# Transformer layer: linear and latent attention, gated feed-forward blocks in split precision

A Trainium2 kernel in Tile, and a series of changes to it. Each change is traced through the code, then its result is given.

The kernel runs a transformer layer whose large products use a high and a low float32r part of each operand, summed in PSUM. The feed-forward blocks replace eight block products by seven (`SEVEN`): `load7` brings weight blocks into four "wr" slots, `sums7` forms three of their sums in "ws" tiles and the fourth in place, `split7` makes the two parts in five "w" slots, and `seven` issues the matmuls. Hidden results go to DRAM and come back through `feed`, window by window, as operands in "x" and "xb" tiles. `_InOrder` keeps the tensor, vector, scalar and gpsimd instructions issued through it in program order. Tile supplies the semaphores between engines and DMAs and the waits for slots.

## The inputs

The reference program's inputs, by name, type and shape:

~~~text
x: float32 [1, 1024, 1024]
p: float32 [1, 1, 1024, 256]
ffn1_norm: float32 [1, 1024]
ffn1_w_in: float32 [1, 1024, 5632]
ffn1_w_out: float32 [1, 2816, 1024]
mix_norm: float32 [1, 1024]
mix_w_in: float32 [1, 1024, 6872]
gla_alpha_w: float32 [1, 16, 512]
gla_alpha_b: float32 [1, 512]
gla_out_norm: float32 [1, 1024]
gla_w_out: float32 [1, 1024, 1024]
ckv_norm: float32 [1, 128]
dsa_w_out: float32 [1, 1024, 1024]
rel_bias: float32 [32, 8]
mix_w_out: float32 [1, 1024, 1024]
ffn2_norm: float32 [1, 1024]
ffn2_w_in: float32 [1, 1024, 5632]
ffn2_w_out: float32 [1, 2816, 1024]
ple_norm: float32 [1, 1024]
ple_w_gate: float32 [1, 1024, 1024]
ple_w_proj: float32 [1, 256, 1024]
final_norm: float32 [1024]
~~~

## The kernel

This version passes the check below. Parts that the changes do not touch are left out, as marked.

~~~python
import collections
import math
from contextlib import ExitStack
import numpy as np
import concourse.bass as bass
import concourse.tile as tile
from concourse import mybir
F32 = mybir.dt.float32
FR = mybir.dt.float32r
U8 = mybir.dt.uint8
I32 = mybir.dt.int32
AF = mybir.ActivationFunctionType
ALU = mybir.AluOpType
AX = mybir.AxisListType
NOSYNC = mybir.DependencyInfo(mybir.DependencyClass.NoSync, mybir.DependencyReason.DATA)
PSUM = bass.MemoryType.PSUM
DRAM = bass.MemoryType.DRAM
P = 128
T = 1024
KD = 8
NF = 22
KP = KD // 2
FP = NF // 2
WINDOWS = ((0, 4), (4, 8), (8, 11))
ORDER = (0, 1, 2, 3, 4, 5, 6, 7)
AHEAD = 4
EPS = 1e-6
TOPK_PACE = 7.0
LAT_SHARE = 0.99
H = 4
LEVELS = (1, 2, 4, 8, 16, 32, 64)
AH = 8
SCALE = 128.0 ** -0.5
LOW31 = 2 ** 31 - 1
TINY = 2.0 ** -126
SIGNED = 6
TOPK_ROUND = 5.0
FUTURE = -2.0e38
NEG = -1.0e30
SEVEN = (1, 5, 6, 3, 7, 2, 4)
BLOCKS = ((1, 1), (1, 2), (2, 1), (2, 2))
BANK = {1: 0, 6: 0, 7: 0, 4: 0, 5: 1, 3: 1, 2: 2}
G1, GM, G2, GP, GF, GO = (8 * i for i in range(6))
GAB, GCK, NG = 48, 52, 53
MISC, IQ, DKV, GQ, GK, GV, DQ, GR, GT = 0, 1, 5, 6, 10, 14, 22, 30, 38
def F(ap):
    return ap.bitcast(F32)
class Layer:
    def __init__(self, tc, a):
        self.tc, self.nc, self.a = tc, tc.nc, a
        self.pe = None
        self.te, self.ve, self.ac, self.pl = (_InOrder(tc, getattr(tc.nc, e)) for e in ("tensor", "vector", "scalar", "gpsimd"))
    def pool(self, name, bufs=1, side=None, space=None):
        kw = {}
        if space is not None:
            kw["space"] = space
        if space is not DRAM:
            kw["reuse_waits"] = "tile"
        if side is not None:
            kw["side"] = side
        cm = self.tc.tile_pool(name=name, bufs=bufs, **kw)
        return cm
    def unit(self, pool, tag, name, dtype=F32, bufs=None, shape=(P, T)):
        kw = {} if bufs is None else {"bufs": bufs}
        return pool.tile(list(shape), dtype, tag=tag, name=name, **kw)
    def banks(self, **tags):
        if self.pe is not None:
            self.pe.close()
        self.pe = ExitStack()
        self.pp = self.pe.enter_context(self.pool("ps" + "".join(tags), space=PSUM))
        self.tags = tags
        self.turn = {"d": 0, "s": 0}
    def psum(self, shape, dtype, tag=None, name=None):
        if tag in self.tags:
            return self.pp.tile(shape, dtype, tag=tag, name=name, bufs=self.tags[tag])
        more = {"d": "e", "s": "t"}[tag]
        own = {"d": 2, "s": 1}[tag]
        n = own + self.tags.get(more, 0)
        i = self.turn[tag]
        self.turn[tag] = (i + 1) % n
        if i < own:
            return self.pg.tile(shape, dtype, tag=tag, name=name, bufs=own)
        return self.pp.tile(shape, dtype, tag=more, name=name, bufs=self.tags[more])
    def raw(self, src, kt, small=None):
        if small is not None:
            raw = small.tile([P, kt * P], F32, tag="m", name="wr")
        else:
            raw = self.wp.tile([P, kt * P], F32, tag="wr", name="wr", bufs=4)
        self.nc.sync.dma_start(raw, src)
        return raw
    def weight(self, src, kt, small=None, ac=None, eng=None, raw=None):
        nc = self.nc
        if raw is None:
            raw = self.raw(src, kt, small)
        if small is not None:
            wh, wl = (small.tile([P, kt * P], FR, tag="m", name=n) for n in ("wh", "wl"))
        else:
            wh, wl = (self.wp.tile([P, kt * P], FR, tag="w", name=n, bufs=5) for n in ("wh", "wl"))
        (ac or nc.scalar).activation(wh, raw, AF.Copy)
        (eng or self.weng).tensor_tensor(wl, raw, F(wh), op=ALU.subtract)
        return wh, wl
    def dense(self, src, kt, xs, w=None, halves=(0, 1), te=None, mid=None, order=None):
        te = te or self.nc.tensor
        wh, wl = w or self.weight(src, kt)
        ps = {h: self.psum([P, 512], F32, tag="d", name="pd") for h in halves}
        for i, k in enumerate(order or range(kt)):
            self.column(te, ps, (wh, wl), k, xs[k], i == 0, i == kt - 1)
            if mid is not None and i == kt - 3:
                next(mid, None)
        return [(slice(h * 512, h * 512 + 512), ps[h]) for h in halves]
    def column(self, te, ps, w, k, x, first, last):
        (wh, wl), (xh, xl) = w, x
        ks = slice(k * P, (k + 1) * P)
        for ww, moving in ((wh, (xh, xl)), (wl, (xh,))):
            for h in ps:
                for v in moving:
                    te.matmul(ps[h], ww[:, ks], v[:, h * 512:h * 512 + 512],
                              start=first and ww is wh and v is xh, stop=last and ww is wl)
    def split(self, src, pool, tag, gain=None, ac=None, eng=None):
        ac, eng = ac or self.nc.scalar, eng or self.nc.vector
        xh = pool.tile([P, T], FR, tag=tag, name="xh")
        xl = pool.tile([P, T], FR, tag=tag, name="xl")
        if gain is None:
            ac.activation(xh, src, AF.Copy)
            eng.tensor_tensor(xl, src, F(xh), op=ALU.subtract)
        else:
            g = self.gains[:, gain:gain + 1]
            ac.activation(xh, src, AF.Copy, scale=g)
            eng.scalar_tensor_tensor(xl, src, g, F(xh), op0=ALU.mult, op1=ALU.subtract)
        return xh, xl
    def rfactor(self, ss, n, out, direct=True, c0=0, c1=8):
        for _ in self.rsteps(ss, n, out, self.nc.tensor, direct, c0, c1):
            pass
    def rsteps(self, ss, n, out, te, direct=True, c0=0, c1=8):
        nc = self.nc
        nb = c1 - c0
        r = self.rp.tile([P, 8], F32, tag="r8", name="r8", bufs=2)[:, :nb]
# ... lines 138 to 155 left out
        rt = self.rp.tile([P, P], F32, tag="rt", name="rt", bufs=1)
        nc.vector.tensor_copy(rt[:nb, :], pt[:nb, :P])
        row = self.dr.tile([nb, P], F32, name="d_r")
        nc.sync.dma_start(row, rt[:nb, :])
        w = row[:, :]
        nc.sync.dma_start(out[:, c0 * P:c1 * P], bass.AP(w.tensor, w.offset, [[0, P], [1, nb * P]]))
    def products(self, a, w, plain):
        jobs = [_Job(a[w + "i"][f], KP, f < plain) for f in range(NF)]
        for wi, (k0, k1) in enumerate(WINDOWS):
            jobs += [_Job(a[f"{w}o{wi}"][n], k1 - k0) for n in range(KP)]
        return jobs
    def start(self, jobs):
        self.jobs = jobs
        self.loaded, self.ready, self.todo = 0, [], collections.defaultdict(list)
        self.next = (0, 0)
        self.load7()
    def load7(self):
        if self.loaded < len(self.jobs):
            j = self.jobs[self.loaded]
            self.loaded += 1
            for r, row in enumerate(((2, 1), (1, 1))):
                t = self.wp.tile([P, 1024], F32, tag="wr", name="wr", bufs=4)
                self.nc.sync.dma_start(t[:, :2 * j.n], j.src[r])
                for c in range(2):
                    j.blk[row[0], c + 1] = t[:, c * j.n:(c + 1) * j.n]
            j.w = {1: j.blk[1, 1], 2: j.blk[1, 2], 4: j.blk[2, 2], 7: j.blk[2, 1]}
    def sums7(self, job, step, eng=None):
        if job >= len(self.jobs):
            return
        j = self.jobs[job]
        p, x, y, op = (
            (5, (2, 1), (2, 2), ALU.add), (6, 5, (1, 1), ALU.subtract),
            (3, (1, 2), 6, ALU.subtract), (7, (1, 1), (2, 1), ALU.subtract))[step]
        x, y = (j.blk[v] if isinstance(v, tuple) else j.w[v] for v in (x, y))
        if p != 7:
            j.w[p] = self.wsp.tile([P, 512], F32, tag="ws", name="ws")[:, :j.n]
        (eng or self.pl).tensor_tensor(j.w[p], x, y, op=op)
    def headrest(self, src, n):
        w = self.wp.tile([P, 2, 512], FR, tag="w", name="w", bufs=5)
        self.ac.activation(w[:, 0, :n], src, AF.Copy)
        self.ve.tensor_tensor(w[:, 1, :n], src, F(w[:, 0, :n]), op=ALU.subtract)
        return w
    def split7(self):
        job, q = self.next
        if job < len(self.jobs):
            j = self.jobs[job]
            self.ready.append(self.headrest(j.blk[BLOCKS[q]] if j.plain else j.w[SEVEN[q]], j.n))
            self.next = (job, q + 1) if q < (3 if j.plain else 6) else (job + 1, 0)
    def seven(self, job):
        j, ps = self.jobs[job], {}
        for q, p in enumerate(SEVEN):
            at = BANK[p]
            new = at not in ps
            if new:
                ps[at] = self.psum([P, 512], F32, tag="d", name="pd")
            w = self.ready.pop(0)
            for i in range(j.n // P):
                x = j.ops[p][i]
                for ww, half in ((0, 0), (0, 1), (1, 0)):
                    self.te.matmul(ps[at], w[:, ww, i * P:(i + 1) * P], x[:, half * 512:half * 512 + 512],
                                   start=new and i == 0 and ww == 0 and half == 0,
                                   stop=(i + 1) * P == j.n and ww == 1, skip_group_check=True)
            j.done(p, ps[at])
            self.split7()
            step = q - 3 if job == 0 else q
            if 0 <= step < 4:
                self.sums7(job + 1, step, self.ve if job in self.crowded else None)
            if step == 3:
                self.load7()
            for f in self.todo.pop((job, q), []):
                f()
            yield q
    def later(self, job, q, f):
        self.todo[job + q // 7, q % 7].append(f)
    def head(self, src, pool, tag, gain=None):
        o = pool.tile([P, T], FR, tag=tag, name="xo")
        if gain is None:
            self.ac.activation(o[:, :512], src, AF.Copy)
        else:
            self.ac.activation(o[:, :512], src, AF.Copy, scale=gain)
        return o
    def rest(self, o, src, gain=None):
        if gain is None:
            self.ve.tensor_tensor(o[:, 512:], src, F(o[:, :512]), op=ALU.subtract)
        else:
            self.ve.scalar_tensor_tensor(o[:, 512:], src, gain, F(o[:, :512]), op0=ALU.mult, op1=ALU.subtract)
    def part(self, src, pool, tag):
        o = self.head(src, pool, tag)
        self.rest(o, src)
        return o
    def ffn(self, x, square, R, rs, gain2, d, keep, pool, hp, xa, follow, beside=None):
        nc = self.nc
        plain = sum(j.plain for j in self.jobs)
        lo, hi = slice(0, 512), slice(512, 1024)
        self.crowded = [NF + w * KP - i for w in range(len(WINDOWS)) for i in (1, 0)]
        place = x.place
        def m(name="m"):
            return pool.tile([P, 512], F32, tag="m", name=name)
        if plain:
            for _ in range(4):
                self.split7()
            for j in range(KD):
                x.tile(j)
            for j in range(KD):
                square(j, x.hs[j])
            self.split7()
            self.split7()
            self.load7()
            x.sums(5)
            x.scaled()
            self.split7()
            self.split7()
            self.load7()
        ops = [{p: [None] * (k1 - k0) for p in SEVEN} for k0, k1 in WINDOWS]
        H = [None] * KD
        hid, ts, sp = d["hid"], d["ts"], d["sp"]
        def apart(p, j):
            return p in (5, 6) and j < FP - 1
        def source(p, j):
            t, h = {1: (hid[2 * j], lo), 2: (hid[2 * j + 1], lo), 3: (hid[2 * j + 1], hi), 5: (ts[2 * j], lo),
                    4: (ts[2 * j], hi), 6: (ts[2 * j + 1], lo), 7: (ts[2 * j + 1], hi)}[p]
            return t[:, h]
        def dues(wi):
            k0, k1 = WINDOWS[wi]
            split = [not apart(p, j) for p in SEVEN for j in range(k0, k1)]
            n = sum(split)
            return [sum(sum(split[:c + 1]) <= min(n, -(-n * t // 12)) for c in range(len(split))) for t in range(14)]
        def feed(wi):
            k0, k1 = WINDOWS[wi]
            todo = [(p, i) for p in SEVEN for i in range(k1 - k0)]
            n, asked = len(todo), []
            def ask():
                while todo and len(asked) < 6:
                    p, i = todo.pop(0)
                    t = None
                    if not apart(p, k0 + i):
                        t = m("b")
                        nc.sync.dma_start(t, source(p, k0 + i))
                    asked.append((t, p, i))
            ask()
            yield 0
            for c in range(n):
                ask()
                t, p, i = asked.pop(0)
                if t is None:
                    pl, tag = place(p)
                    ops[wi][p][i] = o = pl.tile([P, T], FR, tag=tag, name="xo")
                    nc.sync.dma_start(F(o), sp[2 * (k0 + i) + p - 5])
                else:
                    ops[wi][p][i] = self.part(t, *place(p))
                yield c + 1
        def bring(n):
            for j in (2 * n, 2 * n + 1):
                H[j] = hp.tile([P, T], F32, tag="h", name="hr")
                nc.sync.dma_start(H[j], (keep or self.a["xT"])[j])
        us = {}
        def sums(f):
            b1, b2 = us.pop(f - 1), us.pop(f)
            def store(p, src):
                if apart(p, f // 2):
                    xh, xl = (pool.tile([P, 512], FR, tag="m", name="m") for _ in range(2))
                    self.ac.activation(xh, src, AF.Copy)
                    self.ve.tensor_tensor(xl, src, F(xh), op=ALU.subtract)
                    for h, t in ((lo, xh), (hi, xl)):
                        nc.sync.dma_start(sp[2 * (f // 2) + p - 5][:, h], F(t))
            ta, tb = (hp.tile([P, T], F32, tag="h", name="ts") for _ in range(2))
            self.later(f + 1, 2, lambda: (
                self.ve.tensor_tensor(ta[:, lo], b1[:, hi], b1[:, lo], op=ALU.subtract),
                self.pl.tensor_tensor(tb[:, hi], b2[:, hi], b1[:, hi], op=ALU.subtract)))
            part = hi if apart(5, f // 2) else slice(0, T)
            self.later(f + 1, 3, lambda: store(5, ta[:, lo]))
            self.later(f + 1, 4, lambda: self.ve.tensor_tensor(tb[:, lo], b2[:, hi], ta[:, lo], op=ALU.subtract))
            self.later(f + 1, 5, lambda: (
                self.pl.tensor_tensor(ta[:, hi], b2[:, lo], tb[:, lo], op=ALU.subtract), store(6, tb[:, lo]),
                nc.sync.dma_start(ts[f - 1][:, part], ta[:, part]), nc.sync.dma_start(ts[f][:, part], tb[:, part])))
        def hidden(f):
            g = pool.tile([P, T], F32, tag="t", name="g")
            u = us[f] = (hp if f or plain else pool).tile([P, T], F32, tag="h" if f or plain else "t", name="u")
            tt = self.ve.tensor_tensor
            def times_r(t, h):
                (self.ve if f in self.crowded else self.pl).tensor_tensor(t, t, R[:, h], op=ALU.mult)
            def final(A):
                self.ve.scalar_tensor_tensor(u[:, lo], A, 0.5, g[:, lo], op0=ALU.mult, op1=ALU.mult)
                nc.sync.dma_start(hid[f], u)
                if f % 2:
                    sums(f)
            def done(p, ps):
                if p in (1, 5, 6):
                    t, h = {1: (g, lo), 5: (u, hi), 6: (g, hi)}[p]
                    self.ac.activation(t[:, h], ps, AF.Copy)
                elif p == 7:
                    tt(u[:, hi], u[:, hi], ps, op=ALU.add)
                    self.ac.activation(g[:, hi], g[:, hi], AF.Silu)
                    times_r(g[:, hi], hi)
                elif p == 4:
                    self.ve.scalar_tensor_tensor(u[:, hi], u[:, hi], 0.5, g[:, hi], op0=ALU.mult, op1=ALU.mult)
                    self.ac.activation(g[:, lo], g[:, lo], AF.Silu)
                    times_r(g[:, lo], lo)
                    self.later(f + 1, 1, lambda: final(ps))
                else:
                    h = lo if p == 2 else hi
                    tt(g[:, h], g[:, h], ps, op=ALU.add)
                    tt(g[:, h], g[:, h], R[:, h], op=ALU.mult)
            def first(p, ps):
                if p == 3:
                    held.append(ps)
                    return
                if p == 7:
                    next(rs, None)
                    done(3, held.pop())
                done(p, ps)
            held = []
            return done if f or plain else first
        def added(n, begin):
            def done(p, ps):
                i, h = {1: (0, lo), 5: (1, hi), 6: (0, hi), 3: (0, hi), 7: (1, hi), 2: (0, lo), 4: (1, lo)}[p]
                if begin and p == 1:
                    for x in (2 * n, 2 * n + 1):
                        H[x] = hp.tile([P, T], F32, tag="h", name="hr")
                t = H[2 * n + i][:, h]
                if begin and p in (1, 5, 6, 4):
                    self.ac.activation(t, ps, AF.Copy)
                else:
                    self.ve.tensor_tensor(t, t, ps, op=ALU.add)
            return done
        def late(x, h):
            t = m()
            nc.sync.dma_start(t, (keep or self.a["xT"])[x][:, h])
            self.later(NF + 2, 2 * x + (h is hi), lambda: self.ve.tensor_tensor(H[x][:, h], H[x][:, h], t, op=ALU.add))
# ... lines 385 to 390 left out
        pps, ws = [], []
        def matmuls(f, kp, i, a, h, first, last):
            w, o, ps = ws[f][2 * a + i], x.alone[2 * kp + i, h], pps[f][a, h]
            ks = slice(kp * P, (kp + 1) * P)
            for ww, v in ((0, 0), (0, 512), (1, 0)):
                self.te.matmul(ps, w[:, ww, ks], o[:, v:v + 512], start=first and ww == 0 and v == 0,
                               stop=last and ww == 1)
        def evacuate(f):
            g = pool.tile([P, T], F32, tag="t", name="g")
            u = us[f] = (pool.tile([P, T], F32, tag="t", name="u") if f + 1 < plain else
                         hp.tile([P, T], F32, tag="h", name="u"))
            for a, t in enumerate((g, u)):
                for h in (lo, hi):
                    self.ve.tensor_tensor(t[:, h], pps[f][a, h.start], R[:, h], op=ALU.mult)
            self.ac.activation(g, g, AF.Silu)
            self.ve.scalar_tensor_tensor(u, u, 0.5, g, op0=ALU.mult, op1=ALU.mult)
            nc.sync.dma_start(hid[f], u)
            if f % 2:
                sums(f)
        if plain:
# ... lines 411 to 419 left out
            for a, h in ((0, 0), (0, 512), (1, 0), (1, 512)):
# ... lines 421 to 428 left out
                for kp in range(KP):
                    for i in range(2):
                        matmuls(1, kp, i, a, h, kp == 0 and i == 0, kp == KP - 1 and i == 1)
            self.sums7(plain, 0, self.ve)
            self.split7()
            self.sums7(plain, 1, self.ve)
            self.sums7(plain, 2, self.ve)
            self.split7()
            self.split7()
            x.sums(7)
            self.sums7(plain, 3, self.ve)
            self.split7()
            self.later(plain, 1, lambda: evacuate(1))
            self.later(plain, 0, lambda: x.sums(4))
            for q in (1, 2):
                self.later(plain, q, lambda q=q: x.rests(4, (2 * q - 2, 2 * q - 1)))
        else:
            end = KD - 1
            self.later(0, 0, lambda: (x.tile(end, (0,)), x.bare(7, (KP - 1,))))
            self.later(0, 1, lambda: (x.heads(7), x.rests(7), x.tile(end, (1,))))
            self.later(0, 2, lambda: (next(rs), x.bare(4, (KP - 1,)), x.heads(4)))
            self.later(0, 3, lambda: x.rests(4))
        feeds, made, turn = None, 0, 0
        follow, raws, xn = list(follow), [], None
        for job in range(plain, len(self.jobs)):
            if job < NF:
                self.jobs[job].done = hidden(job)
            out = job - NF
            last = job == len(self.jobs) - 1
            if out + 1 in (0, KP, 2 * KP):
                wi = (out + 1) // KP
                made, turn = 0, 0
                total, freed = 7 * (WINDOWS[wi][1] - WINDOWS[wi][0]), self.jobs[job].n // P
                due = dues(wi)
            if out == 2 * KP:
                square, Rn, rsn = self.squares(pool)
                xn = [None] * KD
            def take(*js):
                for j in js:
                    xn[j] = self.split(H[j], xa, "x", gain2 + j, self.ac, self.ve)
            for q in self.seven(job):
                if feeds is not None and out + 1 not in (-1, KP - 1, 2 * KP - 1):
                    turn += 1
                    while made < min(total, due[turn], freed * turn):
                        made = next(feeds)
                    if made == total:
                        feeds = None
                if out + 2 in (0, KP, 2 * KP) and q == 5:
                    feeds = feed((out + 2) // KP)
                    next(feeds)
                if 0 <= out < KP - 1 and q == 2:
                    bring(out + 1)
                if out == 1 and q in (3, 5):
                    for h in (lo, hi):
                        late(q // 4, h)
                if out > 2 * KP and q in (2, 4):
                    j = 2 * (out - 2 * KP - 1) + (q == 4)
                    square(j, H[j])
                    if j < 2:
                        take(j)
# ... lines 489 to 499 left out
    def squares(self, tpool):
        ss = self.unit(self.rp, "ss", "ss", bufs=1)
        R = self.unit(self.rp, "R", "R", bufs=1)
        def square(j, h, tpool=tpool):
            if j == 0:
                self.ac.activation(ss, h, AF.Square)
            else:
                sq = self.unit(tpool, "t", "sq")
                self.ac.activation(sq, h, AF.Square)
                self.ve.tensor_tensor(ss, ss, sq, op=ALU.add)
        return square, R, self.rsteps(ss, T, R, self.te)
    def run(self):
        tc, nc, a = self.tc, self.nc, self.a
# ... lines 513 to 515 left out
        self.pg = es.enter_context(self.pool("psg", space=PSUM))
        self.dr = dr = es.enter_context(self.pool("dr", space=DRAM))
        self.weng = nc.vector
        d = {}
        for nm, n in (("h", 8), ("q", 4), ("k", 4), ("v", 8), ("sgr", 8), ("dq", 8), ("gate", 16),
                      ("og", 16), ("od", 16), ("hid", NF), ("h2", KD)):
            d[nm] = [dr.tile([P, T], F32, name=f"d_{nm}{i}") for i in range(n)]
        d["sp"] = [dr.tile([P, T], F32, name=f"d_sp{i}") for i in range(2 * (FP - 1))]
        d["ts"] = [dr.tile([P, T], F32, name=f"d_ts{i}") for i in range(NF)]
        d["dkv"] = dr.tile([P, T], F32, name="d_dkv")
        d["bias"] = dr.tile([P, AH, 256], F32, name="d_bias")
        d["rel"] = dr.tile([AH, 384], F32, name="d_rel")
# ... lines 528 to 530 left out
        ex = ExitStack()
        xp = ex.enter_context(self.pool("x", bufs=16, side="right"))
        ef = ExitStack()
        hp = _Tagged(ef.enter_context(self.pool("h1")), {"h": 8})
        fp = self.wsp = _Tagged(ef.enter_context(self.pool("f1")), {"xb": 12, "t": 3, "m": 7, "ws": 3})
        self.gains = cp.tile([P, NG], F32, name="gains")
        nc.sync.dma_start(self.gains, a["gains"])
        self.first = []
        self.start(self.products(a, "w1", 2))
        hs = []
        for j in range(KD):
# ... lines 542 to 545 left out
        self.ident = cp.tile([P, P], F32, name="ident")
        nc.sync.dma_start(self.ident, a["consts"][:, 0:128])
        self.ones = cp.tile([P, P], F32, name="ones")
        nc.vector.memset(self.ones, 1.0)
        self.mhalf = cp.tile([P, 16], F32, name="mhalf")
# ... lines 551 to 573 left out
        ex = ExitStack()
        xp = ex.enter_context(self.pool("x2", bufs=16, side="right"))
        ey = ExitStack()
        yp = ey.enter_context(self.pool("y", bufs=16))
        hp = _Tagged(ey.enter_context(self.pool("h2")), {"h": 8})
        em = ExitStack()
        mg = _Tagged(em.enter_context(self.pool("mg")), {"t": 3})
        hs = [None] * KD
        fp = None
        x = _Operands(self, hs, G2, False, lambda p: (yp, "x") if p in (1, 2, 3, 5) else (fp, "xb"))
        square, R, rs = self.squares(mg)
        self.wsp = _Halves(mg)
        def begin():
            self.start(self.products(a, "w2", 0))
            for i in (0, 1, 3, 2):
                self.sums7(0, i, self.ve)
        last = self.mixer_out(d, mg, xp, yp, hp, x, square, begin)
        for _ in range(3):
            self.split7()
        em.close()
        ex.close()
        ef = ExitStack()
        fp = self.wsp = _Tagged(ef.enter_context(self.pool("f2")), {"xb": 12, "t": 3, "m": 7, "ws": 3})
        self.load7()
        x.heads(6, range(KP - 1))
        last()
        x.bare(6, (KP - 1,))
        x.heads(6, (KP - 1,))
        x.rests(6)
        square(KD - 1, hs[KD - 1], fp)
        pxs = []
        def embedding():
            for j in range(2):
                pj = self.unit(fp, "t", "pj")
                nc.sync.dma_start(pj, a["pT"][j])
                pxs.append(self.split(pj, fp, "xb"))
        hs, xs, R, rs = self.ffn(x, square, R, rs, GP, d, d["h2"], fp, hp, yp, (a["wpg"][0], a["wpg"][1]), embedding)
        ss = self.unit(fp, "xb", "ss")
        Rf = self.unit(fp, "xb", "Rf")
        for half in range(2):
            cs = slice(half * 512, half * 512 + 512)
            def gate(n):
                return self.dense(a["wpg"][n], KD, xs, halves=(half,))[0][1]
            def proj(n, te=None):
                return self.dense(None, 2, pxs, w=self.weight(a["wpp"][n], 2, fp), halves=(half,), te=te)[0][1]
            done = []
            if half == 0:
                ws = [self.first.pop(0) for _ in range(2)]
                pgs = [{0: self.psum([P, 512], F32, tag="d", name="pd")} for _ in ws]
# ... lines 623 to 675 left out
    def mixer_in(self, xs, R, d, mk, mv):
# ... lines 677 to 679 left out
        cm = mk.tile([P, P], F32, name="cm")
        nc.sync.dma_start(cm, a["consts"][:, 256:384])
        self.m1 = mk.tile([P, 256], F32, name="m1")
# ... lines 683 to 687 left out
        def proj(i, **kw):
            return self.dense(wm[i], KD, xs, **kw)
# ... lines 690 to 693 left out
        self.misc = misc = mi.tile([P, T], F32, name="misc")
        for hs, pm in first[0]:
            nc.vector.tensor_tensor(misc[:, hs], pm, R[:, hs], op=ALU.mult)
        zero = mv.tile([P, T], F32, tag="ev", name="zero", bufs=2)
        nc.vector.memset(zero, 0.0)
        kst = mx.tile([P, T], FR, name="kst")
        kz0 = mx.tile([P, T], FR, name="kz0")
        kz1 = mx.tile([P, T], FR, name="kz1")
        klo = mx.tile([P, T], FR, tag="rl", name="klo", bufs=2)
# ... lines 703 to 710 left out
        iw = mx.tile([P, 8, 8], F32, name="iw")
        sc = [None, None] + [mk.tile([P, (b + 1) * P], F32, name=f"sc{b}") for b in range(2, 8)]
        self.sc = sc
        def index_query(n):
            q = mv.tile([P, T], F32, tag="ev", name="iq", bufs=2)
            for hs, pq in proj(IQ + n) if n else first[1]:
                nc.vector.tensor_tensor(q[:, hs], pq, R[:, hs], op=ALU.mult)
            qh = [mx.tile([P, T], FR, tag="qh", name="qh", bufs=4) for _ in range(2)]
            ql = mx.tile([P, T], FR, tag="ql", name="ql", bufs=2)
# ... lines 720 to 726 left out
        def index_score(n, qh, ql):
            for b in range(2, 8):
                nk = (b + 1) * P
                bs = slice(b * P, (b + 1) * P)
                for i in range(2):
# ... lines 732 to 740 left out
                    r = mx.tile([P, T], F32, tag="rl", name="relu", bufs=2)
# ... lines 742 to 759 left out
        dkv = mv.tile([P, T], F32, tag="ev", name="dkv", bufs=2)
# ... lines 761 to 787 left out
    def topk(self, sc, cm, mv):
# ... lines 789 to 791 left out
        def small(name, dtype=F32):
            return mv.tile([P, 6], dtype, name=f"k_{name}")
# ... lines 794 to 796 left out
        junk = [mv.tile([P, T], U8, name=f"k_junk{i}") for i in range(2)]
# ... lines 798 to 818 left out
        def update(bit, signed):
            c = slice(SIGNED - 2, 6) if signed else slice(0, SIGNED - 2)
            ve.tensor_tensor(t[:, c], s[:, c], thr[:, c], op=ALU.is_ge)
            ve.tensor_scalar(inc[:, c], t[:, c], -2.0 ** 31 if bit == 31 else 2.0 ** bit, None, op0=ALU.mult)
            ve.tensor_tensor(key[:, c], key[:, c], inc[:, c], op=ALU.bitwise_or)
            if bit == 31:
                ve.tensor_scalar(flip[:, c], key[:, c], 31, None, op0=ALU.arith_shift_right)
                ve.tensor_scalar(flip[:, c], flip[:, c], LOW31, None, op0=ALU.bitwise_xor)
                ve.tensor_scalar(flip[:, c], flip[:, c], LOW31 if signed else -2 ** 31, None,
                                 op0=ALU.bitwise_and if signed else ALU.bitwise_or)
# ... lines 829 to 864 left out
        for b in bl:
            n, c = (b + 1) * P, slice(b - 2, b - 1)
            le = junk[:, :n]
            eq, cum = (mv.tile([P, T], F32, tag="ev", name=nm, bufs=2)[:, :n] for nm in ("eq", "cum"))
# ... lines 869 to 876 left out
    def project(self, todo, xs, R, mv):
        nc = self.nc
        for w, dst, kind in todo:
            z = mv.tile([P, T], F32, tag="ev", name="z", bufs=2)
# ... lines 881 to 889 left out
    def gla(self, d, gp):
        nc, a = self.nc, self.a
        c8 = "p (c t) -> p c t"
        lm = gp.tile([P, len(LEVELS), 64], U8, name="lm")
        lf = gp.tile([P, len(LEVELS) * 64], F32, tag="A", name="lf", bufs=1)
        nc.sync.dma_start(lf, a["consts"][:, 1024:])
        nc.vector.tensor_copy(lm, lf.rearrange("p (l t) -> p l t", t=64))
        aw = gp.tile([P, H * P], F32, name="aw")
        nc.sync.dma_start(aw, a["alpha_w"])
        BUFS = {"e": 3, "X": 2, "o": 2}
        def u(tag, shape=(P, T), dtype=F32):
            return gp.tile(list(shape), dtype, tag=tag, name=f"g_{tag}", bufs=BUFS.get(tag, 1))
        def quarters(n=P):
            for g in range(2):
                yield slice(g * 4, g * 4 + 4), self.psum([P, 4, n], F32, tag="s", name="pq"), range(4 * g, 4 * g + 4)
        for h in range(H):
# ... lines 906 to 923 left out
            V = u("V", shape=(P, 8, 256))
# ... lines 925 to 932 left out
            A = u("A", shape=(P, 8, P))
# ... lines 934 to 939 left out
            for li, m in enumerate(LEVELS):
                nn = T // (2 * m)
                v3 = lambda t: t.rearrange("p (n j) -> p n j", j=2 * m)
                E, X = u("e"), u("X")
# ... lines 944 to 962 left out
            dec = gp.tile([P, 8], F32, tag="dec", name="dec", bufs=2)
# ... lines 964 to 978 left out
            S = u("S", shape=(P, 8, 256))
# ... lines 980 to 1023 left out
    def latent(self, d, mk, at):
        nc, a = self.nc, self.a
        BUFS = {"l": 5, "pt": 4, "q": 4, "ct": 2}
        def u(tag, shape=(P, T), dtype=F32):
            return at.tile(list(shape), dtype, tag=tag, name=f"a_{tag}", bufs=BUFS.get(tag, 1))
# ... lines 1029 to 1032 left out
        J = u("l")[:, :P]
# ... lines 1034 to 1039 left out
        X = u("pt", shape=(P, 4, 256))
# ... lines 1041 to 1060 left out
        ckh = at.tile([P, 8, P], FR, name="ckh")
        ckl = at.tile([P, 8, P], FR, name="ckl")
# ... lines 1063 to 1071 left out
        for pair in range(AH // 2):
            qs = []
            bias = at.tile([P, 2, 256], F32, tag="bias", name="bias", bufs=2)
# ... lines 1075 to 1079 left out
            for b in range(8):
# ... lines 1081 to 1084 left out
                for i in range(2):
# ... lines 1086 to 1095 left out
                    nm = at.tile([P, 256], F32, tag="nm", name="nm", bufs=4)
# ... lines 1097 to 1100 left out
                    st = at.tile([P, 6], F32, tag="st", name="st", bufs=4)
# ... lines 1102 to 1143 left out
                oh = at.tile([P, 256], FR, tag="oh", name="oh", bufs=2)
                ol = at.tile([P, 256], FR, tag="ol", name="ol", bufs=2)
                nc.scalar.activation(oh, pv[:, :256], AF.Copy)
                nc.vector.tensor_tensor(ol, pv[:, :256], F(oh), op=ALU.subtract)
                for i in range(2):
                    j = 2 * pair + i
# ... lines 1150 to 1152 left out
    def reload(self, src, pool):
        nc = self.nc
        xs = []
        for j in range(KD):
            xh = pool.tile([P, T], FR, tag="x", name="xh")
            xl = pool.tile([P, T], FR, tag="x", name="xl")
            nc.sync.dma_start(F(xh), src[2 * j])
            nc.sync.dma_start(F(xl), src[2 * j + 1])
            xs.append((xh, xl))
        return xs
    def mixer_out(self, d, mg, xp, yp, hp, x, square, begin):
        nc, a = self.nc, self.a
        xs, ys, hs = [], [], x.hs
        ogs = self.reload(d["og"], xp)
        for n in range(KD):
            g = mg.tile([P, T], F32, tag="t", name="g")
            nc.sync.dma_start(g, d["gate"][n])
            y = hp.tile([P, T], F32, tag="h", name=f"y{n}")
            for h_, py in self.dense(a["wgo"][n], KD, ogs):
                nc.vector.tensor_tensor(y[:, h_], py, g[:, h_], op=ALU.mult)
            ys.append(y)
        ods = self.reload(d["od"], yp)
        for n in range(KD):
            g = mg.tile([P, T], F32, tag="t", name="g")
            nc.sync.dma_start(g, d["gate"][8 + n])
            y = ys[n]
            for h_, py in self.dense(a["wdo"][n], KD, ods):
                nc.vector.tensor_tensor(g[:, h_], py, g[:, h_], op=ALU.mult)
            nc.gpsimd.tensor_tensor(y, y, g, op=ALU.add)
            xs.append(self.split(y, xp, "x"))
        w = raws = None
        for n in range(KD):
            if n == KD - 2:
                raws = [self.raw(a["wmo"][i], KD) for i in (n, n + 1)]
                begin()
                w = self.weight(None, KD, raw=raws[0])
            h = hs[n] = hp.tile([P, T], F32, tag="h", name=f"hm{n}")
            nc.sync.dma_start(h, d["h"][n])
            pss = self.dense(a["wmo"][n], KD, xs, w=w)
            if n == KD - 2:
                w = self.weight(None, KD, raw=raws[1])
                self.split7()
            def add(n=n, h=h, pss=pss):
                for h_, py in pss:
                    self.ve.tensor_tensor(h[:, h_], py, h[:, h_], op=ALU.add)
                nc.sync.dma_start(d["h2"][n], h)
            if n == KD - 1:
                return add
            add()
            x.tile(n)
            square(n, h)
            if n % 2 == 0:
                x.sums(5, (n // 2,))
                x.scaled((n // 2,))
            else:
                for p in (6, 7, 4):
                    x.bare(p, (n // 2,))
class _InOrder:
    def __init__(self, tc, eng):
        self.tc, self.eng, self.last = tc, eng, None
    def __getattr__(self, name):
        def call(*args, **kw):
            ins = getattr(self.eng, name)(*args, **kw)
            if self.last is not None:
                self.tc.add_manual_dep(ins.ins, self.last, NOSYNC, reason="program order")
            self.last = ins.ins.name
            return ins
        return call
class _Job:
    def __init__(self, src, kps, plain=False):
        self.src, self.n, self.blk, self.plain = src, kps * P, {}, plain
class _Halves:
    def __init__(self, pool):
        self.pool, self.half = pool, None
    def tile(self, shape, dtype, tag, name):
        if self.half is None:
            t = self.pool.tile([P, T], dtype, tag="t", name=name)
            t, self.half = t[:, :512], t[:, 512:]
        else:
            t, self.half = self.half, None
        return t
class _Operands:
    def __init__(self, layer, hs, gain, plain, place):
        self.k, self.hs, self.plain, self.place = layer, hs, plain, place
        self.xs = {p: [None] * KP for p in SEVEN}
        self.alone, self.at = {}, {}
        self.gains = [layer.gains[:, gain + j:gain + j + 1] for j in range(KD)]
    def tile(self, j, which=(0, 1, 2)):
        lo, hi = slice(0, 512), slice(512, 1024)
        k, h, g = self.k, self.hs[j], self.gains[j]
        two = ([(1, lo)] + [(0, hi)] * self.plain) if j % 2 == 0 else [(3, hi), (2, lo)]
        two = [t for i, t in enumerate(two) if i in which]
        os = [k.head(h[:, c], *self.place(p), g) for p, c in two]
        for (p, c), o in zip(two, os):
            k.rest(o, h[:, c], g)
            self.alone[j, c.start] = o
            if p:
                self.xs[p][j // 2] = o
    def scaled(self, kps=range(KP)):
        for c in (slice(0, 512), slice(512, 1024)):
            for kp in kps:
                t = self.hs[2 * kp][:, c]
                self.k.ac.activation(t, t, AF.Copy, scale=self.gains[2 * kp])
    def sums(self, p, kps=range(KP)):
        self.bare(p, kps)
        self.heads(p, kps)
        if p != 4:
            self.rests(p, kps)
    def bare(self, p, kps=range(KP)):
        lo, hi = slice(0, 512), slice(512, 1024)
        for kp in kps:
            y1, y2 = self.hs[2 * kp], self.hs[2 * kp + 1]
            if p == 5:
                self.at[p, kp] = o = y1[:, lo]
                self.k.ve.tensor_tensor(o, y1[:, hi], o, op=ALU.subtract)
            else:
                self.at[p, kp] = o = {6: y1[:, lo], 7: y1[:, hi], 4: y2[:, lo]}[p]
                self.k.ve.scalar_tensor_tensor(o, y2[:, lo] if p == 4 else y2[:, hi], self.gains[2 * kp + 1],
                                               y1[:, hi] if p == 7 else y1[:, lo], op0=ALU.mult, op1=ALU.subtract)
    def heads(self, p, kps=range(KP)):
        for kp in kps:
            self.xs[p][kp] = self.k.head(self.at[p, kp], *self.place(p), self.gains[2 * kp] if p == 5 else None)
    def rests(self, p, kps=range(KP)):
        for kp in kps:
            self.k.rest(self.xs[p][kp], self.at[p, kp], self.gains[2 * kp] if p == 5 else None)
class _Tagged:
    def __init__(self, pool, bufs):
        self.p, self.b = pool, bufs
    def tile(self, shape, dtype, tag=None, name=None, bufs=None):
        return self.p.tile(shape, dtype, tag=tag, name=name, bufs=bufs or self.b.get(tag, 1))
def _bucket(dist):
    d = np.maximum(dist, 0)
    ratio = np.maximum(d, 1).astype(np.float32) / np.float32(16)
    large = 16 + (np.log(ratio) / np.float32(math.log(8.0)) * np.float32(16)).astype(np.int32)
    return np.where(d < 16, d, np.minimum(large, 31))
def _consts():
    i = np.arange(P)
    c = np.zeros((P, 1024 + len(LEVELS) * 64), np.float32)
    c[:, 0:128] = np.eye(P)
    c[:, 128:256] = np.eye(P)[::-1]
# ... lines 1293 to 1303 left out
def _tiles(w, n):
    kt = w.shape[0] // P
    return np.ascontiguousarray(w.reshape(kt, P, n, P).transpose(2, 1, 0, 3).reshape(n, P, kt * P))
def _blocks(w, kp, n, pairs):
    w = w.reshape(kp, 2, P, 2, n, P) if pairs == "far" else w.reshape(kp, 2, P, n, 2, P).transpose(0, 1, 2, 4, 3, 5)
    w = w.transpose(4, 3, 2, 1, 0, 5)[:, ::-1]
    return np.ascontiguousarray(w).reshape(n, 2, P, 2 * kp * P)
def _cols(v):
    return v.reshape(-1, P).T
# ... lines 1313 to 1341 left out
def kernel(**inputs):
# ... lines 1343 to 1346 left out
    aps = {n: nc.dram_tensor(n, v.shape, mybir.dt.from_np(v.dtype), kind="ExternalInput").ap()
           for n, v in arrays.items()}
    aps["out"] = nc.dram_tensor("out", (KD, P, T), F32, kind="ExternalOutput").ap()
# ... lines 1350 to 1355 left out
~~~

## The check

Each version is built for the chip and then run in the instruction-level simulator with its race detector on. The run must end, and the outputs must be finite and agree with the reference within bounds. A version can fail by a data race (a PSUM bank conflict among them), a semaphore race, a deadlock, NaN or inf, wrong values, a read of memory that it has not written, or a refusal by the build. The simulator fills memory that was never written with NaN and refuses most reads of bytes that still belong to an earlier tile. Tile gives a tile its slot at its first write; tiles of one tag take their slots in the order in which the code first writes them, while other ready work may be reordered; a deadlock over slots is found when the kernel is built.

## Change 1, to the kernel above

~~~diff
--- before.py
+++ after.py
@@ -247,7 +247,7 @@
         nc = self.nc
         plain = sum(j.plain for j in self.jobs)
         lo, hi = slice(0, 512), slice(512, 1024)
-        self.crowded = [NF + w * KP - i for w in range(len(WINDOWS)) for i in (1, 0)]
+        self.crowded = (NF - 1, NF)
         place = x.place
         def m(name="m"):
             return pool.tile([P, 512], F32, tag="m", name=name)
@@ -269,17 +269,10 @@
         ops = [{p: [None] * (k1 - k0) for p in SEVEN} for k0, k1 in WINDOWS]
         H = [None] * KD
         hid, ts, sp = d["hid"], d["ts"], d["sp"]
-        def apart(p, j):
-            return p in (5, 6) and j < FP - 1
         def source(p, j):
             t, h = {1: (hid[2 * j], lo), 2: (hid[2 * j + 1], lo), 3: (hid[2 * j + 1], hi), 5: (ts[2 * j], lo),
                     4: (ts[2 * j], hi), 6: (ts[2 * j + 1], lo), 7: (ts[2 * j + 1], hi)}[p]
             return t[:, h]
-        def dues(wi):
-            k0, k1 = WINDOWS[wi]
-            split = [not apart(p, j) for p in SEVEN for j in range(k0, k1)]
-            n = sum(split)
-            return [sum(sum(split[:c + 1]) <= min(n, -(-n * t // 12)) for c in range(len(split))) for t in range(14)]
         def feed(wi):
             k0, k1 = WINDOWS[wi]
             todo = [(p, i) for p in SEVEN for i in range(k1 - k0)]
@@ -288,7 +281,7 @@
                 while todo and len(asked) < 6:
                     p, i = todo.pop(0)
                     t = None
-                    if not apart(p, k0 + i):
+                    if wi or p not in (5, 6):
                         t = m("b")
                         nc.sync.dma_start(t, source(p, k0 + i))
                     asked.append((t, p, i))
@@ -300,7 +293,7 @@
                 if t is None:
                     pl, tag = place(p)
                     ops[wi][p][i] = o = pl.tile([P, T], FR, tag=tag, name="xo")
-                    nc.sync.dma_start(F(o), sp[2 * (k0 + i) + p - 5])
+                    nc.sync.dma_start(F(o), sp[2 * i + p - 5])
                 else:
                     ops[wi][p][i] = self.part(t, *place(p))
                 yield c + 1
@@ -311,23 +304,23 @@
         us = {}
         def sums(f):
             b1, b2 = us.pop(f - 1), us.pop(f)
-            def store(p, src):
-                if apart(p, f // 2):
+            def apart(p, src):
+                if f < 2 * WINDOWS[0][1]:
                     xh, xl = (pool.tile([P, 512], FR, tag="m", name="m") for _ in range(2))
                     self.ac.activation(xh, src, AF.Copy)
                     self.ve.tensor_tensor(xl, src, F(xh), op=ALU.subtract)
                     for h, t in ((lo, xh), (hi, xl)):
-                        nc.sync.dma_start(sp[2 * (f // 2) + p - 5][:, h], F(t))
+                        nc.sync.dma_start(sp[f - 1 + p - 5][:, h], F(t))
             ta, tb = (hp.tile([P, T], F32, tag="h", name="ts") for _ in range(2))
             self.later(f + 1, 2, lambda: (
                 self.ve.tensor_tensor(ta[:, lo], b1[:, hi], b1[:, lo], op=ALU.subtract),
                 self.pl.tensor_tensor(tb[:, hi], b2[:, hi], b1[:, hi], op=ALU.subtract)))
-            part = hi if apart(5, f // 2) else slice(0, T)
-            self.later(f + 1, 3, lambda: store(5, ta[:, lo]))
             self.later(f + 1, 4, lambda: self.ve.tensor_tensor(tb[:, lo], b2[:, hi], ta[:, lo], op=ALU.subtract))
             self.later(f + 1, 5, lambda: (
-                self.pl.tensor_tensor(ta[:, hi], b2[:, lo], tb[:, lo], op=ALU.subtract), store(6, tb[:, lo]),
-                nc.sync.dma_start(ts[f - 1][:, part], ta[:, part]), nc.sync.dma_start(ts[f][:, part], tb[:, part])))
+                self.pl.tensor_tensor(ta[:, hi], b2[:, lo], tb[:, lo], op=ALU.subtract),
+                nc.sync.dma_start(ts[f - 1], ta), nc.sync.dma_start(ts[f], tb)))
+            self.later(f + 1, 3, lambda: apart(5, ta[:, lo]))
+            self.later(f + 1, 5, lambda: apart(6, tb[:, lo]))
         def hidden(f):
             g = pool.tile([P, T], F32, tag="t", name="g")
             u = us[f] = (hp if f or plain else pool).tile([P, T], F32, tag="h" if f or plain else "t", name="u")
@@ -459,7 +452,6 @@
                 wi = (out + 1) // KP
                 made, turn = 0, 0
                 total, freed = 7 * (WINDOWS[wi][1] - WINDOWS[wi][0]), self.jobs[job].n // P
-                due = dues(wi)
             if out == 2 * KP:
                 square, Rn, rsn = self.squares(pool)
                 xn = [None] * KD
@@ -469,7 +461,7 @@
             for q in self.seven(job):
                 if feeds is not None and out + 1 not in (-1, KP - 1, 2 * KP - 1):
                     turn += 1
-                    while made < min(total, due[turn], freed * turn):
+                    while made < min(total, -(-total * turn // 13), freed * turn):
                         made = next(feeds)
                     if made == total:
                         feeds = None
@@ -520,7 +512,7 @@
         for nm, n in (("h", 8), ("q", 4), ("k", 4), ("v", 8), ("sgr", 8), ("dq", 8), ("gate", 16),
                       ("og", 16), ("od", 16), ("hid", NF), ("h2", KD)):
             d[nm] = [dr.tile([P, T], F32, name=f"d_{nm}{i}") for i in range(n)]
-        d["sp"] = [dr.tile([P, T], F32, name=f"d_sp{i}") for i in range(2 * (FP - 1))]
+        d["sp"] = [dr.tile([P, T], F32, name=f"d_sp{i}") for i in range(2 * KP)]
         d["ts"] = [dr.tile([P, T], F32, name=f"d_ts{i}") for i in range(NF)]
         d["dkv"] = dr.tile([P, T], F32, name="d_dkv")
         d["bias"] = dr.tile([P, AH, 256], F32, name="d_bias")
@@ -1180,17 +1172,15 @@
                 nc.vector.tensor_tensor(g[:, h_], py, g[:, h_], op=ALU.mult)
             nc.gpsimd.tensor_tensor(y, y, g, op=ALU.add)
             xs.append(self.split(y, xp, "x"))
-        w = raws = None
+        w = None
         for n in range(KD):
             if n == KD - 2:
-                raws = [self.raw(a["wmo"][i], KD) for i in (n, n + 1)]
                 begin()
-                w = self.weight(None, KD, raw=raws[0])
             h = hs[n] = hp.tile([P, T], F32, tag="h", name=f"hm{n}")
             nc.sync.dma_start(h, d["h"][n])
             pss = self.dense(a["wmo"][n], KD, xs, w=w)
             if n == KD - 2:
-                w = self.weight(None, KD, raw=raws[1])
+                w = self.weight(a["wmo"][n + 1], KD)
                 self.split7()
             def add(n=n, h=h, pss=pss):
                 for h_, py in pss:
~~~

The diff limits `sp` to the first window, stores `ts` whole, paces the feed by operand count, shortens `crowded`, and drops the early `raws` loads. Two things are to be checked: whether the "wr" and "w" slots taken around `begin()` are released without a circular wait, and whether `feed` delivers each operand, from the matching `sp` or `ts` half, before `seven` reads it.

`begin()` gives job 0 two "wr" tiles; the `dense` of `KD - 2` takes a third, and `self.weight(a["wmo"][n + 1], KD)` a fourth. The two `wmo` tiles are released by their own `activation` and `tensor_tensor`, which leaves two slots for job 1's `load7`. In "w", `wh` and `wl` of both blocks and job 0's first split make five. The next three splits reuse slots released by matmuls of those two `dense` calls, written earlier. The sums that the shorter `crowded` moves to `self.pl` have "wr" and "ws" operands in SBUF and wait on earlier instructions. No wait points forward.

For `f` 1, 3, 5, 7, `apart` stores operands 5 and 6 in `sp[f - 1]` and `sp[f]`. `feed` reads `sp[2 * i + p - 5]` with `2 * i` equal to `f - 1`, head half first, as `part` lays it out. Windows 1 and 2 read the low halves of `ts`, now stored whole.

Before product `q` of a window's first job, `turn` is 7 + q. For 28 operands `made` is 16, 18, 20, 22, 24, 26, 28 against 4(q + 1) needed. For 21 it is 12, 13, 15, 17, 18, 20, 21 against 3(q + 1). Every operand is in time, and `freed * turn` still bounds `made`.

Verdict: it passes the check.

Result: the version passed the check.

## Change 2, on top of change 1

~~~diff
--- before.py
+++ after.py
@@ -323,7 +323,7 @@
             self.later(f + 1, 5, lambda: apart(6, tb[:, lo]))
         def hidden(f):
             g = pool.tile([P, T], F32, tag="t", name="g")
-            u = us[f] = (hp if f or plain else pool).tile([P, T], F32, tag="h" if f or plain else "t", name="u")
+            u = us[f] = hp.tile([P, T], F32, tag="h", name="u")
             tt = self.ve.tensor_tensor
             def times_r(t, h):
                 (self.ve if f in self.crowded else self.pl).tensor_tensor(t, t, R[:, h], op=ALU.mult)
~~~

The diff makes `hidden` take `u` from `hp` under tag "h" in every job, including job 0 of the layer without plain jobs. Two things are to be checked: whether an "h" slot can come free at `u`'s first write without waiting on instructions later in `self.ac`'s order, and whether the "h" tiles held until `sums(1)` finishes fit in eight slots.

In `hidden(0)` of the layer without plain jobs, `u` is first written by `self.ac.activation(t[:, h], ps, AF.Copy)` for `p` 5, at `q == 1`. Tag "h" of pool `h2` has eight slots, all holding the tiles of `hs`. `heads(7)` and `rests(7)`, run from `todo` at (0, 1) after `done`, still read `hs` 0, 2, 4 and 6. `heads(4)` at (0, 2) and `rests(4)` at (0, 3) still read 1, 3, 5 and 7. Eight of eight are held.

`_InOrder` ties each `self.ac` instruction to the one before. The activation waits for a slot; a slot waits for `heads(7)` or `heads(4)`; both are `self.ac` instructions behind that activation. The circle is closed. The splits of blocks 2 and 4, at `q` 1 and 2, stand behind it too, so job 0 keeps its two "wr" tiles, job 1 holds the other two, and job 2's `load7` at `q == 6` waits for good.

The second place would fit: `u` of jobs 0, 1 and 2 with `ta` and `tb` make five of eight. The schedule stops before it.

Verdict: it deadlocks.

Result: the version deadlocked.

~~~text
DeadlockException: Deadlock detected!
Tile wr_15550 (needed by I-15551, InstDMACopy from kernel.py::178) is waiting for a slot of tag 'wr' (without tag= or offset=, a tile's tag is its name) of pool 'w1' (bufs=4); all of that tag's slots are held by wr_15188, wr_15190, wr_15346, wr_15348.
Tile u_15370 (needed by I-15405, InstActivation from kernel.py::1205) is waiting for a slot of tag 'h' of pool 'h2' (bufs=8); all of that tag's slots are held by hm0_14752, hm1_14823, hm2_14896, hm3_14969, hm4_15042, hm5_15115, hm6_15198, hm7_15280.
If the tiles on a line above must be live at the same time, raise bufs= for their tag or give some of them another tag.
  line 1340, in kernel: with tile.TileContext(nc, schedule_with_timeline_sim=True) as tc:
~~~

## Change 3, on top of change 1

~~~diff
--- before.py
+++ after.py
@@ -217,10 +217,9 @@
                                    stop=(i + 1) * P == j.n and ww == 1, skip_group_check=True)
             j.done(p, ps[at])
             self.split7()
-            step = q - 3 if job == 0 else q
-            if 0 <= step < 4:
-                self.sums7(job + 1, step, self.ve if job in self.crowded else None)
-            if step == 3:
+            if q < 4:
+                self.sums7(job + 1, q, self.ve if job in self.crowded else None)
+            if q == 3:
                 self.load7()
             for f in self.todo.pop((job, q), []):
                 f()
@@ -1172,15 +1171,17 @@
                 nc.vector.tensor_tensor(g[:, h_], py, g[:, h_], op=ALU.mult)
             nc.gpsimd.tensor_tensor(y, y, g, op=ALU.add)
             xs.append(self.split(y, xp, "x"))
-        w = None
+        w = raws = None
         for n in range(KD):
             if n == KD - 2:
+                raws = [self.raw(a["wmo"][i], KD) for i in (n, n + 1)]
                 begin()
+                w = self.weight(None, KD, raw=raws[0])
             h = hs[n] = hp.tile([P, T], F32, tag="h", name=f"hm{n}")
             nc.sync.dma_start(h, d["h"][n])
             pss = self.dense(a["wmo"][n], KD, xs, w=w)
             if n == KD - 2:
-                w = self.weight(a["wmo"][n + 1], KD)
+                w = self.weight(None, KD, raw=raws[1])
                 self.split7()
             def add(n=n, h=h, pss=pss):
                 for h_, py in pss:
~~~

The diff gives job 0 the same `sums7` and `load7` timing as other jobs, and loads both last `wmo` weights into `raws` before `begin()`. Two things are to be checked: whether job 0's "wr" tiles have had their last reader when `load7` runs at `q == 3`, and whether the two `raws` and job 0's two tiles share four "wr" slots without a circular wait.

Four `split7` calls before `seven(0)` split blocks 1, 5, 6 and 3 of job 0. The calls at `q` 0, 1 and 2 split 7, 2 and 4, and the call at `q == 3` already reads job 1. All four of job 0's sums were written in `begin()`. When `load7` is reached at `q == 3`, every reader of job 0's "wr" tiles has been written. `sums7(1, 0)` to `sums7(1, 2)` find three unused "ws" slots in `f2`, and job 1's block 5 is first split at `q == 4`, after its sum at `q == 0`.

At `n == KD - 2` the first writes in "wr" come in the order `raws[0]`, `raws[1]`, then job 0's two tiles: four of four. The earlier holders are `wmo` blocks 2 to 5, each released by its own `weight`, written before.

`raws[0]` is released by the `weight` after `begin()`, `raws[1]` by the one after the `dense`. Their "w" slots come from matmuls of earlier `dense` calls, none of which needs job 0's tiles. Job 1's `load7`, written after both, takes these two slots, so no wait turns back on itself.

Verdict: it passes the check.

Result: the version passed the check.

## Change 4, on top of change 1

~~~diff
--- before.py
+++ after.py
@@ -1172,15 +1172,17 @@
                 nc.vector.tensor_tensor(g[:, h_], py, g[:, h_], op=ALU.mult)
             nc.gpsimd.tensor_tensor(y, y, g, op=ALU.add)
             xs.append(self.split(y, xp, "x"))
-        w = None
+        w = raws = None
         for n in range(KD):
             if n == KD - 2:
+                raws = [self.raw(a["wmo"][i], KD) for i in (n, n + 1)]
                 begin()
+                w = self.weight(None, KD, raw=raws[0])
             h = hs[n] = hp.tile([P, T], F32, tag="h", name=f"hm{n}")
             nc.sync.dma_start(h, d["h"][n])
             pss = self.dense(a["wmo"][n], KD, xs, w=w)
             if n == KD - 2:
-                w = self.weight(a["wmo"][n + 1], KD)
+                w = self.weight(None, KD, raw=raws[1])
                 self.split7()
             def add(n=n, h=h, pss=pss):
                 for h_, py in pss:
~~~

The diff loads the last two `wmo` weights into `raws` before `begin()`, and splits them with `weight(None, KD, raw=...)` around the dense of `KD - 2`. Two things are to be checked: whether the two `raws` and job 0's two tiles get and release the four "wr" slots without a circular wait, and whether each `dense` receives the `w` made from its own `wmo` block.

At `n == KD - 2` the first writes in "wr" are `raws[0]`, `raws[1]` and the two tiles of job 0 from `begin()`: four tiles for four slots. Their previous holders, `wmo` blocks 2 to 5, are released by `activation` and `tensor_tensor` calls written earlier. `raws[0]` is released by the `weight` after `begin()`, `raws[1]` by the one after the `dense`. Apart from the `raws` loads, these calls wait only for "w" slots, which matmuls of earlier `dense` calls release. Job 1's `load7` takes the two slots. Job 0's own tiles are last read at `q == 2`, ahead of the `load7` that `step = q - 3` puts at `q == 6`. Every wait points to earlier code.

`raws` is built for `i` in `(n, n + 1)`, so its entries are `wmo` blocks 6 and 7. The first `weight` makes `w` from block 6, and `dense` keeps it through `w or self.weight(src, kt)`. After that `dense`, `w` is replaced by the split of block 7, which the next pass hands to its `dense`. For `n` below 6, `w` is `None` and `dense` loads its own block. Each call gets its own weights.

Verdict: it passes the check.

Result: the version passed the check.
